# A change to a kernel

A Trainium2 kernel in raw Bass. Each change is traced through the code before it is run; then its result is given, and at the end why.

## The inputs

From the reference program:

~~~python
D_MODEL = 2048
BATCH = 1
SEQ = 256
DEPTH = 1
DEC_BATCH = 8
DEC_SEQ = 1
PAST_LEN = 2048
PAGE_SIZE = 128
GDN_HEADS = 8
GDN_DK = 128
GDN_DV = 128
GDN_CONV = 4
GDN_CHUNK = 64
GDN_QK = GDN_HEADS * GDN_DK
GDN_VW = GDN_HEADS * GDN_DV
CONV_CH = 2 * GDN_QK + GDN_VW
DWA_GROUPS = ((128, 1), (512, 4), (2048, 16))
N_DWA_GROUPS = 3
DWA_HEADS = 4
DWA_DH = 128
DWA_WIDTH = N_DWA_GROUPS * DWA_HEADS * DWA_DH
DWA_BLOCK = 128
ROPE_THETA = 10000.0
D_FF = 5632
N_MOD = 9
NORM_EPS = 1e-6
kernel_name = "hybrid_gdn_dilated_window_decoder_step"
F32 = jnp.float32
~~~

The reference program's inputs, by name, type and shape:

~~~text
x_prompt: float32 [1, 256, 2048]
x_sample: float32 [8, 1, 2048]
state_conv: float32 [1, 8, 3, 3072]
state_delta: float32 [1, 8, 8, 128, 128]
cache_kv_w128: float32 [1, 8, 128, 2, 4, 128]
cache_kv_w512: float32 [1, 8, 512, 2, 4, 128]
cache_kv_w2048: float32 [1, 8, 2048, 2, 4, 128]
c_prompt: float32 [1, 2048]
c_sample: float32 [8, 2048]
w_ada: float32 [1, 2048, 18432]
b_ada: float32 [1, 18432]
norm_ffn1: float32 [1, 2048]
w_ffn1_up: float32 [1, 2048, 11264]
w_ffn1_down: float32 [1, 5632, 2048]
norm_mix: float32 [1, 2048]
w_in: float32 [1, 2048, 12816]
conv_w: float32 [1, 4, 3072]
a_log: float32 [1, 8]
dt_bias: float32 [1, 8]
gdn_norm: float32 [1, 128]
w_proj_a: float32 [1, 1024, 2048]
w_proj_b: float32 [1, 512, 2048]
w_out: float32 [1, 2048, 2048]
norm_ffn2: float32 [1, 2048]
w_ffn2_up: float32 [1, 2048, 11264]
w_ffn2_down: float32 [1, 5632, 2048]
norm_final: float32 [2048]
~~~

## The kernel

This version passes the check below. Parts that the changes do not touch are left out, as marked.

~~~python
from contextlib import ExitStack
import numpy as np
import concourse.bass as bass
from concourse import mybir
F32 = mybir.dt.float32
F32R = mybir.dt.float32r
ALU = mybir.AluOpType
ACT = mybir.ActivationFunctionType
AX = mybir.AxisListType
P = 128
D = 2048
KD = D // P
T = 256
NS = 8
NT = T + NS
# ... lines 16 to 21 left out
MW = 10
# ... lines 23 to 26 left out
S = 4
# ... lines 28 to 32 left out
NCH = T // P
HG = 4
NG = NCH * H // HG
LEVELS = 6
EPS = 1e-6
ROPE_THETA = 10000.0
SCALE = float(P) ** -0.5
PANEL = KD * P
QT = 4
QR = P // QT
AG = 512
ATL = AG // P
RAW = 4
# ... lines 46 to 51 stand in the diff
C_ID, C_ONE, C_INCL, C_CUM, C_M1, C_M1T, C_MT = (P * i for i in range(7))
C_SEL = C_MT + LEVELS * P
CONST_W = C_SEL + MW
R_MASK, R_COS, R_SIN = 0, G * T, G * T + NT
ROT_W = R_SIN + NT
P_BADA = 0
P_GAIN = P_BADA + NADA
P_CONV = P_GAIN + 4 * KD
P_GDN = P_CONV + CT * CW
P_ALOG = P_GDN + 1
P_DT = P_ALOG + 1
P_EPS = P_DT + 1
PAR_W = P_EPS + 1
A0, A1 = 32, 32 + H
class At:
    def __init__(self, base, *terms):
        self.base, self.terms = base, terms
    def __add__(self, k):
        return At(self.base + k, *self.terms)
    def slot(self, n):
        assert all(s % n == 0 for s, _ in self.terms)
        return self.base % n
    def turn(self, n):
        assert all(s % n == 0 for s, _ in self.terms)
        return At(self.base // n, *[(s // n, r) for s, r in self.terms])
    def val(self, times=1):
        v = self.base * times
        for s, r in self.terms:
            v = r * (s * times) + v
        return v
# ... lines 82 to 85 left out
FF_HALF = UP + FF_DOWN
# ... lines 87 to 99 left out
        after = k + 1
# ... lines 101 to 113 left out
G_FIRST, G_ALL = ADA_FIRST // 4, NADA // 4
G_N1 = G_FIRST + 2 * G_FF1_HALF
G_QKV = G_N1 + 1
G_DWA = G_QKV + 5
G_OUT = G_DWA + S
G_N2 = G_OUT + 2
G_FF2 = G_N2 + 1
# ... lines 121 to 123 left out
NB = 5
N_FIRST = NB * KD // 4
S_FF1 = 0
S_QKV = S_FF1 + 2 * FF_HALF
S_BA = S_QKV + CT
# ... lines 129 to 133 left out
S_OUT = S_PB + KD // 2
S_FF2 = S_OUT + KD
N_STATE = HB * P // PANEL
N_CACHE = 2 * G * NS * S * P // PANEL
# ... lines 138 to 141 left out
R_QKV = R_FF1_SECOND + R_FF1_HALF
R_N1 = R_QKV + 2
# ... lines 144 to 148 left out
R_OUT = S_OUT + R3 + N_CACHE
R_FF2 = R_OUT + KD + 4 * (G_N2 - G_OUT)
R_N2 = R_FF2 + 2
# ... lines 152 to 158 left out
A_FF_HALF = UP + KD
A_QKV = A_FF1 + 2 * A_FF_HALF
A_BA = A_QKV + CT
# ... lines 162 to 166 left out
A_OUT = A_PB + KD
A_FF2 = A_OUT + KD
# ... lines 169 to 174 left out
    return sum(x is not None for x in body)
# ... lines 176 to 213 left out
def r_ff2(o):
    return R_FF2 + 4 + o * (FF_HALF + 4 * (G_ALL - G_FF2))
def r_pb(k):
    return At(S_PB + R3 + N_CACHE + k)
def build(nc, t):
    ctx = ExitStack()
    with ctx:
# ... lines 221 to 240 left out
        gain = place("gain", [KD, MW])
        gate = place("gate", [KD, MW])
        srt = place("srt", [NT])
        rs = place("rs", [NT])
        ys = place("ys", [KD, NS])
        smp = place("smp", [KD, NS])
        warm = place("warm", [1])
        pick = place("pick", [2, HG, QR])
        both = place("both", [HG, QR])
# ... lines 250 to 263 left out
        t1 = place("t1", [2, T])
# ... lines 265 to 288 left out
        egs = place("egs", [NS])
# ... lines 290 to 301 left out
        stc = place("stc", [CT, 3, NS], F32, gt_at, gt_at + 4 * KD * NT)
        cn = place("cn", [CT, 3, NS])
        cp = place("cp", [CT, 3])
        cs1 = place("cs1", [CT, NS])
# ... lines 306 to 343 left out
        assert cursor[0] <= small_at + 4 * (2 * KD * MW + 2 * NT + 2 * KD * NS)
# ... lines 345 to 384 left out
        ones = con[:, C_ONE:C_ONE + P]
        eps = par[:, P_EPS:P_EPS + 1]
        acc = ctx.enter_context(nc.psum_tensor("acc", [P, BANKS, 512], F32))
        mp = ctx.enter_context(nc.psum_tensor("mp", [P, 4, 512], F32))
        spill = nc.dram_tensor("spill", (P, KD, NT), F32, kind="Internal").ap()
        def heads(bank):
            return mp[:, bank, :].rearrange("p (h q) -> p h q", h=HG)
        def sem(name):
            return ctx.enter_context(nc.semaphore(name))
# ... lines 394 to 414 left out
        dve_link = sem("dve_link")
        cond_ready = sem("cond_ready")
        ada_rows = sem("ada_rows")
        ada_folded = sem("ada_folded")
        ada_taken = sem("ada_taken")
        block_loaded = [sem(f"block_loaded{i}") for i in range(2)]
        block_lo = sem("block_lo")
        block_gate = sem("block_gate")
        block_hidden = sem("block_hidden")
        h_tile = sem("h_tile")
        sample_gated = sem("sample_gated")
        square_ready = sem("square_ready")
# ... lines 427 to 432 stand in the diff
        hidden_hi = sem("hidden_hi")
        hidden_lo = sem("hidden_lo")
        out_ready = sem("out_ready")
        conv_ready = sem("conv_ready")
        hist_ready = sem("hist_ready")
        conv_silu = sem("conv_silu")
        l2_squares = sem("l2_squares")
        l2_summed = sem("l2_summed")
        row_root = sem("row_root")
        l2_spread = sem("l2_spread")
        l2_done = sem("l2_done")
        row_inverse = sem("row_inverse")
# ... lines 445 to 534 left out
            def link(self, ins):
                ins.then_inc(self.sem, 1)
                self.n += 1
                self.eng.wait_ge(self.sem, self.n)
# ... lines 539 to 542 left out
        def wait_taken(eng, a):
            eng.wait_ge(acc_taken[a.slot(BANKS)], (a.turn(BANKS) + 1).val())
        @block.sync
        def _(sp):
            def load(r, src, width=PANEL, first=False):
                if not first:
                    sp.wait_ge(slot_done[r.slot(RAW)], r.turn(RAW).val())
                sp.dma_start(raw[:, r.slot(RAW), 0:width], src).then_inc(panel_loaded[r.slot(RAW)], 16)
            for k in range(RAW):
                load(At(k), t["ada"][4 * ada_group(0) + k], first=True)
            def load_ada(r, g, p):
                if not whole(g):
                    load(r, t["ada"][4 * ada_group(g) + p])
                    return
                first = 4 * (g - g % ATL) + g % ATL
                sp.wait_ge(slot_done[r.slot(RAW)], r.turn(RAW).val())
                sp.dma_start(raw[:, r.slot(RAW), :].rearrange("p (c x) -> p c x", c=ATL),
                             t["ada"][first:first + 13:4, :, AG * p:AG * p + AG].rearrange("c p x -> p c x"))\
# ... lines 561 to 580 left out
            def body_loads(body, r0, w, w0, g0, i, early=None):
                n, m = count(body), 0
                for k, x in enumerate(body):
# ... lines 584 to 609 left out
            bodies(((QKV_BODY, 1),), R_QKV + 4, t["win"], 0, G_QKV, (G_N1,))
# ... lines 611 to 629 left out
            for k in range(KD // 2):
                r = r_pb(k)
                sp.wait_ge(slot_done[r.slot(RAW)], r.turn(RAW).val())
# ... lines 633 to 636 left out
            for o in range(2):
                ffn(r_ff2(o), t["up2"], t["down2"], o, FF2_PLANS[o], G_FF2, None if o else (G_N2,))
            for part in range(4):
                sp.wait_ge(out_ready, (part + 1) * KD // 4)
# ... lines 641 to 649 left out
        def _(pool):
# ... lines 651 to 663 left out
            nc.gpsimd.tensor_tensor(both[:, :, :], pick[:, 0, :, :], pick[:, 1, :, :], ALU.add)\
              .then_inc(picks_ready, 1)
            pool.wait_ge(x_lo, N_FIRST)
            pool.dma_start(con[:, C_INCL:C_SEL], t["con"][:, C_INCL:C_SEL]).then_inc(masks_loaded, 16)
            pool.wait_ge(x_lo, N_FIRST + KD + 1)
# ... lines 669 to 708 left out
        def _(act):
            ch = Chain(act, act_link)
            def split_hi(s, shift, width=PANEL):
                r = raw_place(s, shift)
                act.wait_ge(panel_loaded[r.slot(RAW)], (r.turn(RAW) + 1).val(16))
# ... lines 714 to 716 left out
            def wide_copy(dst, n):
                r = At(R_STATE + n) if n < N_STATE else r_cache(n - N_STATE)
                act.wait_ge(slot_done[r.slot(RAW)], (r.turn(RAW) + 1).val())
                if n >= 2:
                    act.wait_ge(wide_folded, n - 1)
                act.activation(dst[:, n % 2, :, :], heads(3 * (n % 2)), ACT.Copy).then_inc(wide_copied, 1)
            def done(s):
                act.wait_ge(panel_used, (s + 1).val())
            def copy_rows(g, r):
                if not ends(g):
                    return
                act.wait_ge(slot_done[r.slot(RAW)], (r.turn(RAW) + 1).val())
                if g:
# ... lines 730 to 737 stand in the diff
                    act.wait_ge(square_added, 2 + k)
                    act.activation(sq[:, k % 2, :], h[:, k, :], ACT.Square).then_inc(square_ready, 1)
            def norm_group(j):
                act.wait_ge(norm_ready, NB * j + 2)
                act.activation(xhi[:, 4 * j:4 * j + 4, T:NT], smp[:, 4 * j:4 * j + 4, :], ACT.Copy).then_inc(x_hi, 1)
                for q in range(4):
                    k = 4 * j + q
                    act.wait_ge(norm_ready, NB * j + q + 2)
                    act.activation(xhi[:, k, 0:T], t1[:, k % 2, :], ACT.Identity,
                                   bias=mod[:, SH1 + k, 0:1]).then_inc(x_hi, 1)
            def tile_square(buf, n, t0, q, i, stride=4):
                act.wait_ge(h_tile, seq(t0 + q + 1, stride, i).val())
                act.wait_ge(square_added, seq((KD + 2) * n + 2 + q, stride, i).val())
                k = slice(stride * i + q, stride * i + q + 1) if isinstance(i, int) else bass.ds(i * stride + q, 1)
                act.activation(buf[:, q % 2:q % 2 + 1, :], h[:, k, :], ACT.Square).then_inc(square_ready, 1)
            def ready_root():
                act.activation(warm[:, :], par[:, P_EPS:P_EPS + 1], ACT.Sqrt)
            def norm(n, shift, g, r):
                q0 = N_FIRST + (n - 1) * (KD + 1)
                act.wait_ge(norm_ready, q0 + 1)
                act.activation(xhi[:, :, T:NT], smp[:, :, :], ACT.Copy).then_inc(x_hi, 1)
                for k in range(KD):
                    act.wait_ge(norm_ready, q0 + k + 2)
                    act.activation(xhi[:, k, 0:T], t1[:, k % 2, :], ACT.Identity,
                                   bias=mod[:, shift + k, 0:1]).then_inc(x_hi, 1)
# ... lines 763 to 766 left out
            def ffn(n, o, s0, r0, a0, plan, g0, last, begin=(0, 0, 0)):
                for body, rounds, p, r, g in stretches(plan, begin):
                    per, raws = count(body), len(body)
                    def one_round(i):
                        for u in range(per // 2):
                            s = seq(s0 + p + 2 * u, per, i)
                            a = seq(a0 + p + 2 * u, per, i)
# ... lines 774 to 790 left out
                sd = s0 + UP
# ... lines 792 to 816 left out
            act.activation(warm[:, :], cin[:, 0, 0:1], ACT.Sqrt, scale=0.0)
# ... lines 818 to 861 left out
            norm(1, SHM, G_N1, R_N1)
            for x in range(CT):
                split_hi(At(S_QKV + x + 2), At(R_QKV + 4 + spot(QKV_BODY, x + 2)))
                for grp, k in closed_behind(QKV_BODY, x, G_QKV):
                    copy_rows(grp, At(R_QKV + 4 + k))
# ... lines 867 to 899 left out
            act.activation(gr[:, :], mp[:, 0, 0:NT], ACT.Sqrt, bias=eps).then_inc(row_root, 1)
# ... lines 901 to 905 left out
            act.activation(w1[0:H, :], ba[0:H, :], ACT.Exp, scale=-1.0).then_inc(gate_exp, 1)
# ... lines 907 to 909 left out
            act.activation(w1[A0:A1, :], w1[A0:A1, :], ACT.Ln, bias=con[A0:A1, C_ONE:C_ONE + 1])\
# ... lines 911 to 927 left out
            for g in range(NG):
# ... lines 929 to 933 left out
                act.activation(bD[:, :, :], bR[:, :, :], ACT.Exp, scale=-1.0).then_inc(decay_ready, 1)
# ... lines 935 to 1000 left out
            def take_v(sl, g):
# ... lines 1002 to 1007 left out
                act.activation(svn[:, g, :].rearrange("p (b h) -> p b h", b=NS)[:, :, sl],
# ... lines 1009 to 1014 left out
            def exp_scores(sl, b):
                x = sm1 if b else sm0
                act.wait_ge(max_ready, 2 * sl + b + 1)
                act.activation(x[:, :, :], x[:, :, :], ACT.Exp, scale=SCALE, bias=sml[:, b, 1:2],
                               accum_out=sml[:, b, 2:3]).then_inc(exp_ready, 1)
            def bank_tiles(bank):
                return mp[:, bank, 0:G * P].rearrange("p (h q) -> p h q", q=P)
# ... lines 1022 to 1036 left out
            for sl in range(S):
                for j in range(2 * G):
                    swap(sl, j)
                    if sl == 0 and j == 2:
                        act.wait_ge(o_summed, 1)
                        act.activation(ogr[:, :], mp[:, 1, 0:NT], ACT.Sqrt, scale=1.0 / P, bias=eps)\
# ... lines 1043 to 1059 left out
            for k in range(KD):
# ... lines 1061 to 1076 left out
                if k == 9:
                    act.wait_ge(sample_soft, 1)
                    act.activation(sE[0:SB, :], sL[0:SB, :], ACT.Exp, scale=SCALE, bias=ssm[0:SB, 1:2],
# ... lines 1080 to 1098 left out
            norm(2, SH2, G_N2, R_N2)
            for o in range(2):
                ffn(1, o, S_FF2 + o * FF_HALF, r_ff2(o), A_FF2 + o * A_FF_HALF, FF2_PLANS[o], G_FF2, o == 1)
        @block.vector
        def _(dve):
# ... lines 1104 to 1116 left out
            def take_ada(g):
# ... lines 1118 to 1121 left out
                q = 4 * (ada_group(g) + 1 - n)
                bias = par[:, P_BADA + q:P_BADA + q + ATL * n].unsqueeze(2).to_broadcast([P, ATL * n, MW])
                turned = mp[:, 3, :].rearrange("p (t c m) -> p t c m", t=ATL, c=QT)[:, :, :, 0:MW]
                if whole(g):
                    v.tensor_tensor(mod[:, q:q + ATL * n, :].rearrange("p (c t) m -> p c t m", t=ATL),
                                    turned.rearrange("p t c m -> p c t m"),
                                    bias.rearrange("p (c t) m -> p c t m", t=ATL), ALU.add).then_inc(ada_taken, 1)
                    return
                ch.link(v.tensor_reduce(mod[:, q:q + ATL, :], turned.rearrange("p t c m -> p t m c"), AX.X, ALU.add))
                v.tensor_tensor(mod[:, q:q + ATL, :], mod[:, q:q + ATL, :], bias, ALU.add).then_inc(ada_taken, 1)
            for k in range(BANKS):
                dve.sem_inc(acc_taken[k], 1)
# ... lines 1134 to 1152 stand in the diff
                dve.wait_ge(ada_taken, 2 * j + 2)
                v.tensor_tensor(smp[:, b, :], smp[:, b, :], mod[:, SH1 + 4 * j:SH1 + 4 * j + 4, 1:1 + NS], ALU.add)\
                 .then_inc(norm_ready, 1)
                dve.wait_ge(x_hi, NB * j + 1)
                v.tensor_tensor(xlo[:, b, T:NT], smp[:, b, :], xhi[:, b, T:NT].bitcast(F32), ALU.subtract)\
                 .then_inc(x_lo, 1)
                for q in range(4):
                    k = 4 * j + q
                    if q < 3:
                        scaled(q + 1)
                    dve.wait_ge(norm_ready, NB * j + q + 2)
                    dve.wait_ge(x_hi, NB * j + q + 2)
                    v.scalar_tensor_tensor(xlo[:, k, 0:T], t1[:, k % 2, :], mod[:, SH1 + k, 0:1],
                                           xhi[:, k, 0:T].bitcast(F32), ALU.add, ALU.subtract)\
                     .then_inc(x_lo, 1)
            def norm(n, shift, scale):
                q0 = N_FIRST + (n - 1) * (KD + 1)
                dve.wait_ge(ada_taken, units((G_FIRST, G_N1, G_N2)[n]))
# ... lines 1171 to 1187 stand in the diff
                v.tensor_tensor(xlo[:, :, T:NT], smp[:, :, :], xhi[:, :, T:NT].bitcast(F32), ALU.subtract)\
                 .then_inc(x_lo, 1)
                for k in range(KD):
                    if k + 1 < KD:
                        scaled(k + 1)
                    dve.wait_ge(norm_ready, q0 + k + 2)
                    dve.wait_ge(x_hi, q0 + k + 2)
                    v.scalar_tensor_tensor(xlo[:, k, 0:T], t1[:, k % 2, :], mod[:, shift + k, 0:1],
                                           xhi[:, k, 0:T].bitcast(F32), ALU.add, ALU.subtract)\
                     .then_inc(x_lo, 1)
            def set_gate(part, factor, groups=G_ALL):
                dve.wait_ge(ada_taken, units(groups))
                ch.link(v.tensor_scalar(gate[:, :, :], mod[:, part:part + KD, :], factor, None, ALU.mult))
            def take_sublayer(s, a, m0, i, stride, t0):
# ... lines 1202 to 1204 left out
                v.tensor_tensor(ys[:, m, :], acc[:, b, T:NT], gate[:, m, 1:1 + NS], ALU.mult)\
# ... lines 1206 to 1208 left out
                v.scalar_tensor_tensor(h[:, m, 0:T], acc[:, b, 0:T], gt, h[:, m, 0:T],
                                       ALU.mult, ALU.add).then_inc(acc_taken[a.slot(BANKS)], 1)
                dve.wait_ge(sample_gated, seq(t0 + m0 + 1, stride, i).val())
                v.tensor_tensor(h[:, m, T:NT], h[:, m, T:NT], ys[:, m, :], ALU.add).then_inc(h_tile, 1)
            def clear_squares(buf, total):
                v.memset(buf[:, 1, :], 0.0).then_inc(square_added, 1)
                v.memset(total[:, :], 0.0).then_inc(square_added, 1)
            def add_square(buf, total, n, q, i, stride=4):
# ... lines 1217 to 1219 left out
                v.tensor_tensor(total[:, :], total[:, :], buf[:, b, :], ALU.add).then_inc(square_added, 1)
            def ffn(n, o, s0, r0, a0, plan, g0, last, gt, begin=(0, 0, 0)):
                for body, rounds, p, r, g in stretches(plan, begin):
                    per, raws = count(body), len(body)
                    def one_round(i):
                        for u in range(per // 2):
                            s = seq(s0 + p + 2 * u, per, i)
                            a = seq(a0 + p + 2 * u, per, i)
# ... lines 1228 to 1248 left out
                sd, ad = s0 + UP, a0 + UP
# ... lines 1250 to 1261 left out
                                    add_square(sq, sacc, 3 if n else 1, q, i)
                                take_sublayer(seq(sd + 2 * q + 1, 8, i), seq(ad + q, 4, i), q, i, 4, t0)
                            if not (stop and q == 3):
                                split_lo(seq(sd + 2 + 2 * q + k, 8, i), shift, DOWN * P if q < 3 else PANEL)
                with dve.Fori(0, 3 if last else 4) as i:
                    down(i, False)
                if last:
                    down(3, True)
                own_taken(ad + KD - 1)
                dve.wait_ge(h_tile, t0 + KD)
            clear_squares(sq, sacc)
            for k in range(KD):
# ... lines 1274 to 1283 stand in the diff
                    split_lo(At(S_FF1 + s), At(r_start(s)))
                    return
                dve.wait_ge(hi_done, s + 1)
                v.tensor_tensor(wlo[:, s % 2, :], blk[:, s % 2, :], whi[:, s % 2, :].bitcast(F32), ALU.subtract)\
                 .then_inc(block_lo, 1)
            def block_taken(b):
                ph, m = divmod(b, BLK)
                a = At(A_BLK + BLK * b)
                if ph:
                    done(At(S_FF1 + b))
                    for w in (0, 2, 1, 3) if ph == QT - 1 else range(BLK):
                        part = (part_u if w % 2 else part_g)[:, 2 * m + w // 2, :]
                        v.tensor_tensor(part, acc[:, (a + w).slot(BANKS), 0:NT], part, ALU.add)\
# ... lines 1297 to 1326 left out
            take_ada(G_N1)
            def tap(j):
                return par[:, P_CONV + j * CT:P_CONV + (j + 1) * CT]
            for x in range(CT):
                s, a = At(S_QKV + x), At(A_QKV + x)
                split_lo(s + 2, At(R_QKV + 4 + spot(QKV_BODY, x + 2)))
# ... lines 1333 to 1338 left out
                for d in range(1, CW):
                    ins = v.scalar_tensor_tensor(C[:, c, d:T], acc[:, b, 0:T - d], w(CW - 1 - d),
                                                 C[:, c, d:T], ALU.mult, ALU.add)
# ... lines 1342 to 1352 left out
            ch.link(v.tensor_tensor(new, cs1[:, :, :], tap(CW - 1).unsqueeze(2).to_broadcast([P, CT, NS]), ALU.mult))
            for j in range(CW - 1):
                ch.link(v.tensor_tensor(cs1[:, :, :], stc[:, :, j, :],
                                        tap(j).unsqueeze(2).to_broadcast([P, CT, NS]), ALU.mult))
                ins = v.tensor_tensor(new, new, cs1[:, :, :], ALU.add)
# ... lines 1358 to 1365 left out
            ch.link(v.tensor_scalar(ba[A0:A1, :], ba[A0:A1, :], par[A0:A1, P_DT:P_DT + 1], None, ALU.add))
# ... lines 1367 to 1370 left out
            v.reciprocal(gi[:, :], gr[:, :]).then_inc(row_inverse, 1)
# ... lines 1372 to 1381 left out
            ch.link(v.tensor_scalar(w1[0:H, :], w1[0:H, :], 1.0, None, ALU.add))
            ch.link(v.reciprocal(gb[0:H, :], w1[0:H, :]))
            dve.wait_ge(gate_exp, 2)
            ch.link(v.scalar_tensor_tensor(gb[A0:A1, :], ba[A0:A1, :], 0.0, w1[A0:A1, :], ALU.max, ALU.add))
# ... lines 1386 to 1388 left out
            v.tensor_tensor(dgb[0:H, 0, :].rearrange("p (h b) -> p h b", h=H),
                            gb[0:H, T:NT].unsqueeze(1).to_broadcast([H, H, NS]),
                            ident[0:H, 0:H].unsqueeze(2).to_broadcast([H, H, NS]), ALU.mult)
            dve.wait_ge(gate_exp, 3)
            v.tensor_tensor(dgb[A0:A1, 1, :].rearrange("p (h b) -> p h b", h=H),
                            egs[A0:A1, :].unsqueeze(1).to_broadcast([H, H, NS]),
                            ident[A0:A1, A0:A1].unsqueeze(2).to_broadcast([H, H, NS]), ALU.mult)
# ... lines 1396 to 1416 left out
            def mask(col):
                return con[:, col:col + P].unsqueeze(1).to_broadcast([P, HG, P])
            for g in range(NG):
# ... lines 1420 to 1423 left out
                for j, hd in enumerate(hs):
# ... lines 1425 to 1431 left out
                for j, hd in enumerate(hs):
# ... lines 1433 to 1438 left out
                for j, hd in enumerate(hs):
# ... lines 1440 to 1450 left out
                for j, hd in enumerate(hs):
# ... lines 1452 to 1469 left out
                if n:
                    dve.wait_ge(ks_ready, g + 1 - H // HG)
                    for j, hd in enumerate(hs):
                        ins = v.scalar_tensor_tensor(bR[:, j, :], heads(3)[:, j, :], nbE[:, n, hd:hd + 1],
                                                     bR[:, j, :], ALU.mult, ALU.add)
# ... lines 1475 to 1479 left out
                else:
                    for j, hd in enumerate(hs):
                        ins = v.scalar_tensor_tensor(St[:, hd, :], St[:, hd, :], eL[:, n, hd:hd + 1],
                                                     heads(2)[:, j, :], ALU.mult, ALU.add)
# ... lines 1484 to 1486 left out
            for w, first in enumerate((H, 0)):
                v.tensor_copy(kq[:, :, w, :].rearrange("p j (a b) -> p j a b", b=NS),
                              C[:, first:first + H, T:NT].rearrange("p (j a) b -> p j a b", j=N_STATE))
# ... lines 1490 to 1518 left out
            v.tensor_tensor(oT[:, :, T:NT], hb(vd[:, :]), kqs[:, :, 1].rearrange("p (h b) -> p h b", h=H), ALU.add)\
# ... lines 1520 to 1523 left out
            ch.link(v.tensor_reduce(sel[:, :], ident.rearrange("p (q x) -> p x q", q=QT)[:, 0:HG * HG, :],
                                    AX.X, ALU.add))
            for u in range(HG + 1):
                if u < HG:
                    if u >= 2:
                        dve.wait_ge(outer_ready, u - 1)
                    v.tensor_tensor(dd[:, u % 2, :, :], drow[:, :].unsqueeze(1).to_broadcast([P, HG, P]),
                                    sel[:, HG * u:HG * u + HG].unsqueeze(2).to_broadcast([P, HG, P]),
# ... lines 1532 to 1534 left out
                for b in range(HG * (u - 1), HG * u) if u else ():
                    dve.wait_ge(state_loaded[u - 1], 32)
                    dve.wait_ge(outer_ready, u)
                    for j in range(HG):
                        col = HG * b + j
                        st = tbuf[b // 2][:, b % 2, j, :]
                        ins = v.scalar_tensor_tensor(st, st, row3[:, 1, col:col + 1], heads(b % 4)[:, j, :],
                                                     ALU.mult, ALU.add)
# ... lines 1543 to 1554 left out
            def bh(x):
                return x.rearrange("p g (b h) -> p g b h", b=NS)
            def rope(sl, j):
# ... lines 1558 to 1568 left out
                v.tensor_tensor(dst, rc[:, j % 2, :], rw2[:, j % 2, :], ALU.add).then_inc(rope_ready, 1)
# ... lines 1570 to 1576 left out
            def scores_max(sl, b):
# ... lines 1578 to 1582 left out
                if b:
                    v.tensor_tensor(x[:, 0:2, :], mp[:, 1, :].rearrange("p (g k) -> p g k", k=T), masks[:, 0:2, :],
                                    ALU.add)
                    ch.link(v.tensor_tensor(x[:, 2, :], mp[:, 2, 0:T], masks[:, 2, :], ALU.add))
                else:
                    ch.link(v.tensor_tensor(x[:, :, :], mp[:, 0, 0:G * P].rearrange("p (g k) -> p g k", k=P),
                                            masks[:, :, P:T], ALU.add))
                ch.link(v.tensor_reduce(sml[:, b, 0:1], x[:, :, :], AX.XY, ALU.max))
                v.tensor_scalar(sml[:, b, 1:2], sml[:, b, 0:1], -SCALE, None, ALU.mult).then_inc(max_ready, 1)
            def scale_probs(sl, b):
                x = sm1 if b else sm0
                dve.wait_ge(exp_ready, 2 * sl + b + 1)
                ch.link(v.reciprocal(sml[:, b, 3:4], sml[:, b, 2:3]))
# ... lines 1596 to 1602 left out
            for sl in range(S):
                for j in range(2 * G):
                    rope(sl, j)
                    if sl == 0 and j == 2:
                        dve.wait_ge(row_root, 2)
                        v.reciprocal(ogi[:, :], ogr[:, :]).then_inc(row_inverse, 1)
# ... lines 1609 to 1627 left out
            def mix():
# ... lines 1629 to 1631 left out
                ch.link(v.tensor_tensor(sa[:, 0, :], sv[:, 0, :], sv[:, 1, :], ALU.add))
                ch.link(v.tensor_tensor(sa[:, 1, :], sa[:, 0, :], sv[:, 2, :], ALU.add))
                v.tensor_tensor(oB[:, :, T:NT].rearrange("p h b -> p b h"),
                                sa[:, 1, :].rearrange("p (b h) -> p b h", b=NS),
                                mp[:, 2, 0:SB].rearrange("p (b h) -> p b h", b=NS), ALU.add).then_inc(mixed, 1)
# ... lines 1637 to 1640 left out
            for k in range(KD):
# ... lines 1642 to 1660 left out
                if k == 9:
                    dve.wait_ge(sexp_ready, 1)
                    ch.link(v.reciprocal(ssm[0:SB, 3:4], ssm[0:SB, 2:3]))
# ... lines 1664 to 1676 left out
            for k in range(KD // 2):
# ... lines 1678 to 1695 left out
                v.tensor_tensor(mgd[:, 2:4, :], mgd[:, 0:2, :], both_gates[:, q:q + 3:2, :], ALU.add)\
# ... lines 1697 to 1700 left out
            set_gate(GTM, 1.0, (GTM + KD) // 4)
            clear_squares(sqo, sacco)
            dve.wait_ge(h_loaded, 16)
            for x in range(KD):
                add_square(sqo, sacco, 2, x, 0)
                take_sublayer(At(S_OUT + x), At(A_OUT + x), x, 0, KD, T_OUT)
                split_lo(At(S_OUT + x + 2), At(R_OUT + spot(OUT_BODY, x + 2)))
                for grp, _ in closed_behind(OUT_BODY, x - 1, G_OUT):
                    take_ada(grp)
            own_taken(A_FF2 - 1)
            dve.wait_ge(h_tile, T_OUT + KD)
            norm(2, SH2, SC2)
# ... lines 1713 to 1723 stand in the diff
            def turn(dst, src, n=P):
                return nc.tensor.transpose(dst, src, ident[0:n, 0:n])
            def fresh(a):
                pe.wait_ge(acc_taken[a.slot(BANKS)], a.turn(BANKS).val())
            def panel(s, shift, sums):
                r = raw_place(s, shift)
                b = s.slot(SPLIT)
                pe.wait_ge(hi_done, (s + 1).val())
                tile = 0
                for dst, xs, starts, ends in sums:
                    for k, (xh, xl) in enumerate(xs):
                        w = whi[:, b, (tile + k) * P:(tile + k + 1) * P]
# ... lines 1736 to 1738 left out
                pe.wait_ge(slot_done[r.slot(RAW)], (r.turn(RAW) + 1).val())
                tile = 0
                for dst, xs, starts, ends in sums:
                    for k, (xh, _) in enumerate(xs):
# ... lines 1743 to 1746 left out
            def duo(s, r0, a, made, ready, ks):
                for j in range(2 if ks[0] == 0 else 0):
# ... lines 1749 to 1751 left out
                    pe.wait_ge(slot_done[r.slot(RAW)], (r.turn(RAW) + 1).val())
                for k in ks:
                    pe.wait_ge(made, ready(k))
# ... lines 1755 to 1763 left out
            def walk(s, r, a, made, ready):
# ... lines 1765 to 1767 left out
                for ks in (range(KD - 2), range(KD - 2, KD)):
                    for k in ks:
                        xh, xl = xs[k]
                        pe.wait_ge(made, ready(k))
# ... lines 1772 to 1774 left out
                    if ks[0] == 0:
                        pe.wait_ge(slot_done[r.slot(RAW)], (r.turn(RAW) + 1).val())
# ... lines 1777 to 1779 left out
            def wide_sums(r, n, cols):
                pe.wait_ge(panel_loaded[r.slot(RAW)], (r.turn(RAW) + 1).val(16))
# ... lines 1782 to 1791 left out
            def ada(p, g, r):
                pe.wait_ge(panel_loaded[r.slot(RAW)], (r.turn(RAW) + 1).val(16))
                begins = p == 0 and (not whole(g) or g % ATL == 0)
                if begins and g:
                    pe.wait_ge(ada_rows, units(g))
                for j in range(QT):
                    k = QT * (g % ATL) + p if whole(g) else QT * p + j
                    last = mm(mp[QR * j:QR * (j + 1), 2, :], csl[:, k, :], raw[:, r.slot(RAW), j * AG:(j + 1) * AG],
                              start=begins, stop=p == KD // QT - 1 and ends(g))
                last.then_inc(slot_done[r.slot(RAW)], 1)
            def fold(g):
                if not ends(g):
                    return
                pe.wait_ge(ada_rows, units(g + 1))
                if g:
                    pe.wait_ge(ada_taken, units(g))
                for c in range(ATL):
                    last = turn(mp[:, 3, c * P:(c + 1) * P], arow[:, c * P:(c + 1) * P])
                last.then_inc(ada_folded, 1)
            def full(s, shift, a, rows):
# ... lines 1812 to 1821 stand in the diff
                    if x is None:
                        ada(m % 4, g0 + m // 4, At(r0 + k))
                        m += 1
                        if m % 4 == 0:
                            closed.append(g0 + m // 4 - 1)
                        continue
                    if begun and x == 0:
                        begun()
                    elif not (begun and x == 1):
                        full(seq(s0 + x, n, i), seq(r0 + k, len(body), i), seq(a0 + x, n, i), xs)
# ... lines 1832 to 1841 stand in the diff
                    ada(3, g, At(r + 5))
                    duo(At(s0), At(r), At(a0), x_lo, ready, range(10, KD))
                    fold(g)
                return begun
            def ffn(n, o, s0, r0, a0, plan, g0, begun=None, begin=(0, 0, 0)):
                for body, rounds, p, r, g in stretches(plan, begin):
                    if rounds == 1:
                        panels(body, s0 + p, r0 + r, a0 + p, g0 + g, 0, begun)
                    else:
                        with pe.Fori(0, rounds) as i:
                            panels(body, s0 + p, r0 + r, a0 + p, 0, i)
                pe.wait_ge(hidden_lo, (2 * n + o) * HALF + DOWN)
                sd, ad = s0 + UP, a0 + UP
# ... lines 1855 to 1891 left out
                if between is not None:
                    early(between)
                pe.wait_ge(block_lo, b + 1)
                for w in range(BLK):
                    for k in range(QT):
                        last = mm(to(a + w), wlo[:, c, (QT * w + k) * P:(QT * w + k + 1) * P], xs[QT * ph + k][0],
                                  start=False, stop=k == QT - 1)
                last.then_inc(panel_used, 1)
            def early(k):
                ada(k % 4, k // 4, At(k))
            pe.wait_ge(cond_ready, 1)
            for k in range(4):
                early(k)
# ... lines 1905 to 1910 stand in the diff
            for k in range(8, AHEAD - 1):
                early(k)
            for b in range(NBLK):
                block(b, 2 + b // 2 if b % 2 else None, None if b else AHEAD - 1)
                if b < NBLK - 1:
                    for k in range(AHEAD + 2 * b, AHEAD + 2 * b + 2):
                        early(k)
            for o in range(2):
# ... lines 1919 to 1925 stand in the diff
                          start=i == 0, stop=i == n // QT - 1)
            def spread(dst, one, hi, lo, c):
                row = QR * (c % QT) + c // QT
                pick_row = one[:, row:row + 1].to_broadcast([P, P])
                mm(dst, pick_row, hi[:, :], start=True, stop=False)
                return mm(dst, pick_row, lo[:, :], start=False, stop=True)
            full(At(S_BA), R1, At(A_BA), xs)
            full(At(S_Z), R1, At(A_Z), xs)
            full(At(S_Z + 1), R1, At(A_Z + 1), xs)
            pe.wait_ge(ada_taken, units(G_DWA))
            pe.wait_ge(hot_ready, 1)
            for c in range(2 * H):
# ... lines 1938 to 1940 left out
            def l2_spreads(first):
                pe.wait_ge(row_lo, 1)
                for c in range(first, first + 4):
# ... lines 1944 to 1951 left out
            for n in range(NCH):
                last = turn(mp[:, 1, 64 * n:64 * n + 40], gb[0:40, n * P:(n + 1) * P], 40)
# ... lines 1954 to 1957 left out
            for w, m in enumerate((con[:, C_CUM:C_CUM + P], ones)):
# ... lines 1959 to 1967 left out
            def gate_sixths():
                for q in range(2 * KD):
# ... lines 1970 to 1973 left out
                    for k, (xh, xl) in enumerate(xs):
# ... lines 1975 to 1979 left out
                    pe.wait_ge(slot_done[r.slot(RAW)], (r.turn(RAW) + 1).val())
                    for k, (xh, _) in enumerate(xs):
# ... lines 1982 to 1993 left out
            for g in range(NG):
# ... lines 1995 to 1999 left out
                for j, hd in enumerate(hs):
                    last = turn(heads(0)[:, j, :], cG[:, n, hd:hd + 1].to_broadcast([P, P]))
# ... lines 2002 to 2004 left out
                for j, hd in enumerate(hs):
# ... lines 2006 to 2009 left out
                for j, hd in enumerate(hs):
                    last = mm(heads(2)[:, j, :], C[:, hd, cols], C[:, H + hd, cols], start=True, stop=True)
                last.then_inc(qkp_ready, 1)
                for j, hd in enumerate(hs):
                    last = turn(heads(3)[:, j, :], C[:, H + hd, cols])
# ... lines 2015 to 2017 left out
                for j in range(HG):
                    last = turn(heads(1)[:, j, :], bA[:, j, :])
# ... lines 2020 to 2022 left out
                for j in range(HG):
                    last = turn(heads(2)[:, j, :], bQ[:, j, :])
                last.then_inc(qkt_turned, 1)
                pe.wait_ge(kdec_ready, g + 1)
                for j, hd in enumerate(hs):
                    last = turn(heads(3)[:, j, :], C[:, 2 * H + hd, cols])
                last.then_inc(vt_turned, 1)
                fill(7)
                for lv in range(LEVELS):
# ... lines 2032 to 2044 left out
                    if lv < LEVELS - 1:
                        fill(2)
                        pe.wait_ge(xt_ready, g * (LEVELS - 1) + lv + 1)
                        for j in range(HG):
                            last = turn(heads(1)[:, j, :], bXT[:, j, :])
                        last.then_inc(x_turned, 1)
                        fill(1)
                if n:
                    for j, hd in enumerate(hs):
# ... lines 2054 to 2064 left out
                for j, hd in enumerate(hs):
# ... lines 2066 to 2090 left out
            mm(mp[:, 1, 0:HB], ones[0:H, :], dgb[0:H, 0, :], start=True, stop=True)
            mm(mp[:, 1, HB:2 * HB], ones, kdq[:, :], start=True, stop=True)
            turn(mp[:, 0, 0:P], kc[:, :]).then_inc(rows_turned, 1)
            fill(2)
            state_fold(N_STATE - 1)
            mm(mp[:, 3, 0:HB], ones[A0:A1, :], dgb[A0:A1, 1, :], start=True, stop=True).then_inc(rows_ready, 1)
            fill(4)
            pe.wait_ge(delta_ready, 1)
            turn(mp[:, 3, 0:P], dlp[:, :]).then_inc(rows_turned, 1)
# ... lines 2100 to 2111 left out
            def v_turn(sl):
                for b in range(2):
# ... lines 2114 to 2116 left out
                    for g in range(G):
                        last = turn(mp[:, 0 if b else 3, g * P:(g + 1) * P], vs[:, g, b * P:(b + 1) * P])
# ... lines 2119 to 2143 left out
            def probs_turn(sl):
                pe.wait_ge(probs_ready, 2 * sl + 1)
                for g in range(G):
                    last = turn(mp[:, 0, g * P:(g + 1) * P], sm0[:, g, :])
                last.then_inc(pt_turned, 1)
                pe.wait_ge(probs_ready, 2 * sl + 2)
                for kb in range(2):
                    for g in range(G):
                        last = turn(mp[:, 1 + kb, g * P:(g + 1) * P], sm1[:, g, kb * P:(kb + 1) * P])
# ... lines 2153 to 2159 left out
            for sl in range(S):
                for j in range(SLOT):
                    p = SLOT * sl + j
                    full(At(S_DWA + p), r_dwa(p), At(A_DWA + p), xs)
                    if 2 <= j < 6:
                        if sl and j == 2:
                            pe.wait_ge(ob_copied, sl)
                        ada(j - 2, G_DWA + sl, r_dwa(p) + 1)
# ... lines 2168 to 2203 left out
            for k in range(KD):
# ... lines 2205 to 2214 left out
                if k == 11:
                    pe.wait_ge(sample_soft, 3)
                    for g in range(G):
                        mm(mp[:, 1, g * SB:(g + 1) * SB], ones[0:SB, :], sdg[0:SB, g, :], start=True, stop=True)
# ... lines 2219 to 2228 left out
                if k == 8:
                    key_fold(N_CACHE // 2 - 1)
                    for g in range(G):
                        last = mm(mp[0:SB, 2, g:g + 1], sqk[:, g, :], ones[:, 0:1], start=True, stop=True)
                    last.then_inc(srow_ready, 1)
                if k == 10:
                    pe.wait_ge(sample_soft, 2)
                    for g in range(G):
                        last = turn(mp[:, 0, g * SB:(g + 1) * SB], sE[0:SB, g * P:(g + 1) * P], SB)
                    last.then_inc(spt_turned, 1)
            pe.wait_ge(mix_lo, 1)
            bs = [(bhi[:, q, :], blo[:, q, :]) for q in range(S)]
            for k in range(KD // 2):
                a = At(A_PB + 2 * k)
                fresh(a)
                fresh(a + 1)
                panel(At(S_PB + k), r_pb(k), [(to(a), bs, True, True), (to(a + 1), bs, True, True)])
            def first_out():
                walk(At(S_OUT), At(R_OUT), At(A_OUT), merged_lo, lambda k: k // 2 + 1)
# ... lines 2248 to 2257 stand in the diff
    def put(col, m):
        con[:, col:col + P] = m
    def level(s):
        return (i // (2 * s) == j // (2 * s)) & (i // s % 2 == 1) & (j // s % 2 == 0)
    put(C_ID, i == j)
    put(C_ONE, 1.0)
    con[:, C_SEL:C_SEL + MW] = np.arange(P)[:, None] % QR == np.arange(MW)
    put(C_INCL, i >= j)
    put(C_CUM, i <= j)
    put(C_M1, level(1))
    put(C_M1T, level(1).T)
    for lv in range(LEVELS):
# ... lines 2270 to 2273 left out
    for g, dil in enumerate(DILATION):
# ... lines 2275 to 2278 left out
    pos = np.concatenate([np.arange(T), np.full(NS, PAST)]).astype(np.float32)
# ... lines 2280 to 2283 left out
def kernel(**inputs):
# ... lines 2285 to 2304 left out
    cond = np.zeros((QR, D), f4)
    cond[0], cond[1:1 + NS] = x["c_prompt"][0], x["c_sample"]
    w_in = x["w_in"][0]
    at = np.cumsum([0, CT * P, H * P, H, H, GS * P, GS * P, GS * P, D, D])
    part = [w_in[:, at[i]:at[i + 1]] for i in range(9)]
    ba = np.zeros((D, P), f4)
# ... lines 2311 to 2313 left out
    for i, name in enumerate(("norm_ffn1", "norm_mix", "norm_ffn2", "norm_final")):
# ... lines 2315 to 2328 left out
    arrays = dict(
        x=tokens.reshape(NT, KD, P).transpose(2, 1, 0), c=cond.reshape(QR, KD, P).transpose(2, 1, 0),
        par=par, con=con, rot=rot, ada=ada_panels(x["w_ada"][0]),
# ... lines 2332 to 2336 left out
        stc=x["state_conv"][0].reshape(NS, 3, CT, P).transpose(3, 2, 1, 0),
        state=state, cache=np.concatenate(cache_k + cache_v),
    )
    outs = dict(y=(P, KD, NT), conv_p=(P, CT, 3), conv_s=(P, CT, 3, NS), delta_p=(P, H, P),
# ... lines 2341 to 2351 left out
    y = r["y"].transpose(2, 1, 0).reshape(NT, D)
    kv_p, kv_s = [], []
    kv = np.stack([r["k"], r["v"]]).reshape(2, P, G, S, NT).transpose(4, 0, 2, 3, 1)
    for g, win in enumerate(WINDOW):
# ... lines 2356 to 2358 left out
    conv_s = r["conv_s"].transpose(3, 2, 1, 0).reshape(1, NS, 3, CT * P)
    delta_p = r["delta_p"].transpose(1, 0, 2)[None, None]
    delta_s = r["delta_s"].reshape(N_STATE, P, 16, P).transpose(1, 0, 2, 3).reshape(P, H, NS, P).transpose(2, 1, 0, 3)
# ... lines 2362 to 2364 left out
~~~

## The check

Each version is built for the chip and then run in the instruction-level simulator with its race detector on. The run must end, and the outputs must be finite and agree with the reference within bounds. A version can fail by a data race, a semaphore race, a deadlock, NaN or inf, wrong values, a read of memory that it has not written, or a refusal by the build. The simulator fills memory that was never written with NaN and refuses most reads of bytes that still belong to an earlier tile.

## Change 1, to the kernel above

~~~diff
--- before.py
+++ after.py
@@ -46,6 +46,8 @@
 SPLIT = 2
 BANKS = 4
 PROJ = H + S
+TOKENS = (0, P, NT - P)
+SUMS = NT + 16
 NEG = -1.0e30
 SB = S * NS
 HB = H * NS
@@ -427,6 +429,9 @@
         square_added = sem("square_added")
         square_summed = sem("square_summed")
         root_ready = sem("root_ready")
+        sums_added = sem("sums_added")
+        inverse_ready_t = sem("inverse_ready_t")
+        root_spread = sem("root_spread")
         norm_ready = sem("norm_ready")
         x_hi = sem("x_hi")
         x_lo = sem("x_lo")
@@ -730,8 +735,8 @@
                     act.wait_ge(ada_folded, units(g))
                 act.activation(arow[:, :], mp[:, 2, :], ACT.Copy).then_inc(ada_rows, 1)
             def root(n):
-                act.wait_ge(square_summed, n)
-                act.activation(srt[:, :], mp[:, 0, 0:NT], ACT.Sqrt, scale=1.0 / D, bias=eps)\
+                act.wait_ge(sums_added, n // 2)
+                act.activation(srt[:, 0:3], rs[:, 8:11], ACT.Sqrt, scale=1.0 / D, bias=eps)\
                    .then_inc(root_ready, 1)
             def squares():
                 for k in range(KD):
@@ -1134,19 +1139,26 @@
             def own_taken(a_last):
                 for k in range(BANKS):
                     wait_taken(dve, At(a_last - k))
+            def inverse_root(n):
+                dve.wait_ge(square_summed, 2 * n + 1)
+                ch.link(v.tensor_copy(rs[:, 4:7], mp[:, 0, SUMS:SUMS + 3]))
+                dve.wait_ge(square_summed, 2 * n + 2)
+                v.tensor_tensor(rs[:, 8:11], mp[:, 0, SUMS + 4:SUMS + 7], rs[:, 4:7], ALU.add).then_inc(sums_added, 1)
+                dve.wait_ge(root_ready, n + 1)
+                v.reciprocal(rs[:, 0:3], srt[:, 0:3]).then_inc(inverse_ready_t, 1)
             def norm_group(j):
                 b = slice(4 * j, 4 * j + 4)
                 g = par[:, P_GAIN + 4 * j:P_GAIN + 4 * j + 4].unsqueeze(2).to_broadcast([P, 4, MW])
                 v.scalar_tensor_tensor(gain[:, b, :], mod[:, SC1 + 4 * j:SC1 + 4 * j + 4, :], 1.0, g,
                                        ALU.add, ALU.mult)
                 ch.link(v.tensor_tensor(smp[:, b, :], h[:, b, T:NT],
-                                        rs[:, T:NT].unsqueeze(1).to_broadcast([P, 4, NS]), ALU.mult))
+                                        mp[:, 0, T:NT].unsqueeze(1).to_broadcast([P, 4, NS]), ALU.mult))
                 ch.link(v.tensor_tensor(smp[:, b, :], smp[:, b, :], gain[:, b, 1:1 + NS], ALU.mult))
                 def scaled(q):
                     k = 4 * j + q
                     if k >= 2:
                         dve.wait_ge(x_lo, NB * ((k - 2) // 4) + (k - 2) % 4 + 2)
-                    v.scalar_tensor_tensor(t1[:, k % 2, :], h[:, k, 0:T], gain[:, k, 0:1], rs[:, 0:T],
+                    v.scalar_tensor_tensor(t1[:, k % 2, :], h[:, k, 0:T], gain[:, k, 0:1], mp[:, 0, 0:T],
                                            ALU.mult, ALU.mult).then_inc(norm_ready, 1)
                 scaled(0)
                 take_ada(2 * j + 1)
@@ -1171,17 +1183,17 @@
                 g = par[:, P_GAIN + n * KD:P_GAIN + (n + 1) * KD].unsqueeze(2).to_broadcast([P, KD, MW])
                 ch.link(v.scalar_tensor_tensor(gain[:, :, :], mod[:, scale:scale + KD, :], 1.0, g,
                                                ALU.add, ALU.mult))
-                dve.wait_ge(root_ready, n + 1)
-                ch.link(v.reciprocal(rs[:, :], srt[:, :]))
+                inverse_root(n)
+                dve.wait_ge(root_spread, n + 1)
                 ch.link(v.tensor_tensor(smp[:, :, :], h[:, :, T:NT],
-                                        rs[:, T:NT].unsqueeze(1).to_broadcast([P, KD, NS]), ALU.mult))
+                                        mp[:, 0, T:NT].unsqueeze(1).to_broadcast([P, KD, NS]), ALU.mult))
                 ch.link(v.tensor_tensor(smp[:, :, :], smp[:, :, :], gain[:, :, 1:1 + NS], ALU.mult))
                 v.tensor_tensor(smp[:, :, :], smp[:, :, :], mod[:, shift:shift + KD, 1:1 + NS], ALU.add)\
                  .then_inc(norm_ready, 1)
                 def scaled(k):
                     if k >= 2:
                         dve.wait_ge(x_lo, q0 + k)
-                    v.scalar_tensor_tensor(t1[:, k % 2, :], h[:, k, 0:T], gain[:, k, 0:1], rs[:, 0:T],
+                    v.scalar_tensor_tensor(t1[:, k % 2, :], h[:, k, 0:T], gain[:, k, 0:1], mp[:, 0, 0:T],
                                            ALU.mult, ALU.mult).then_inc(norm_ready, 1)
                 scaled(0)
                 dve.wait_ge(x_hi, q0 + 1)
@@ -1274,10 +1286,10 @@
                 add_square(sq, sacc, 0, k, 0)
             dve.wait_ge(x_loaded, 16)
             dve.wait_ge(small_loaded, 48)
-            dve.wait_ge(root_ready, 1)
-            ch.link(v.reciprocal(rs[:, :], srt[:, :]))
+            inverse_root(0)
             take_ada(0)
             dve.wait_ge(ada_taken, 1)
+            dve.wait_ge(root_spread, 1)
             norm_group(0)
             def start_lo(s):
                 if s >= NBLK:
@@ -1713,11 +1725,11 @@
             take_ada(G_N2)
             for o in range(2):
                 ffn(1, o, S_FF2 + o * FF_HALF, r_ff2(o), A_FF2 + o * A_FF_HALF, FF2_PLANS[o], G_FF2, o == 1, GT2)
-            dve.wait_ge(root_ready, 4)
-            ch.link(v.reciprocal(rs[:, :], srt[:, :]))
+            inverse_root(3)
+            dve.wait_ge(root_spread, 4)
             for k in range(KD):
                 v.scalar_tensor_tensor(out[:, k, :], h[:, k, :], par[:, P_GAIN + 3 * KD + k:P_GAIN + 3 * KD + k + 1],
-                                       rs[:, :], ALU.mult, ALU.mult).then_inc(out_ready, 1)
+                                       mp[:, 0, 0:NT], ALU.mult, ALU.mult).then_inc(out_ready, 1)
         @block.tensor
         def _(pe):
             mm = nc.tensor.matmul
@@ -1812,10 +1824,20 @@
                 fresh(a)
                 panel(s, shift, [(to(a), rows, True, True)])
             def total_squares(buf, total, n):
+                def token_sums(src, col):
+                    for c, first in enumerate(TOKENS):
+                        last = mm(mp[:, 0, col + c:col + c + 1], src[:, first:first + P], ones[:, 0:1],
+                                  start=True, stop=True)
+                    last.then_inc(square_summed, 1)
                 pe.wait_ge(square_added, (KD + 2) * (n + 1))
-                mm(mp[:, 0, 0:NT], ones, total[:, :], start=True, stop=False).then_inc(square_summed, 1)
+                token_sums(total, SUMS)
                 pe.wait_ge(square_ready, KD * (n + 1))
-                mm(mp[:, 0, 0:NT], ones, buf[:, 1, :], start=False, stop=True).then_inc(square_summed, 1)
+                token_sums(buf[:, 1, :], SUMS + 4)
+            def spread_root(n):
+                pe.wait_ge(inverse_ready_t, n + 1)
+                for c, first in enumerate(TOKENS):
+                    last = turn(mp[:, 0, first:first + P], rs[:, c:c + 1].to_broadcast([P, P]))
+                last.then_inc(root_spread, 1)
             def panels(body, s0, r0, a0, g0, i, begun=None):
                 m, n, closed = 0, count(body), []
                 for x, k in worked(body):
@@ -1832,10 +1854,11 @@
                     for g in closed:
                         fold(g)
                     closed = []
-            def walked(s0, a0, r, ready, g):
+            def walked(s0, a0, r, ready, g, n):
                 def begun():
-                    for m in range(2):
-                        ada(m, g, At(r + 2 + m))
+                    ada(0, g, At(r + 2))
+                    spread_root(n)
+                    ada(1, g, At(r + 3))
                     duo(At(s0), At(r), At(a0), x_lo, ready, range(0, 5))
                     ada(2, g, At(r + 4))
                     duo(At(s0), At(r), At(a0), x_lo, ready, range(5, 10))
@@ -1905,6 +1928,7 @@
             pe.wait_ge(small_loaded, 48)
             total_squares(sq, sacc, 0)
             fold(0)
+            spread_root(0)
             for k in range(4, 8):
                 early(k)
             fold(1)
@@ -1919,7 +1943,7 @@
                 ffn(0, o, S_FF1 + o * FF_HALF, R_FF1_SECOND if o else R_FF1, A_FF1 + o * A_FF_HALF,
                     FF1_PLANS[o], G_FIRST + o * G_FF1_HALF, None, FF1_BEGIN[o])
             panels(QKV_BODY, S_QKV, R_QKV + 4, A_QKV, G_QKV, 0,
-                   walked(S_QKV, A_QKV, R_QKV, lambda k: N_FIRST + k + 2, G_N1))
+                   walked(S_QKV, A_QKV, R_QKV, lambda k: N_FIRST + k + 2, G_N1, 1))
             def strip_sums(bank, c, n, src):
                 q, i = c % QT, c // QT
                 return mm(mp[QR * q:QR * (q + 1), bank, 0:NT], hot[:, QR - 1 - i:2 * QR - 1 - i], src,
@@ -2248,10 +2272,11 @@
                 full(At(S_OUT + 1), At(R_OUT + 1), At(A_OUT + 1), xs)
             panels(OUT_BODY, S_OUT, R_OUT, A_OUT, G_OUT, 0, first_out)
             total_squares(sqo, sacco, 2)
-            begun = walked(S_FF2, A_FF2, R_FF2, lambda k: N_FIRST + KD + 1 + k + 2, G_N2)
+            begun = walked(S_FF2, A_FF2, R_FF2, lambda k: N_FIRST + KD + 1 + k + 2, G_N2, 2)
             for o in range(2):
                 ffn(1, o, S_FF2 + o * FF_HALF, r_ff2(o), A_FF2 + o * A_FF_HALF, FF2_PLANS[o], G_FF2,
                     None if o else begun)
+            spread_root(3)
 def constants():
     i, j = np.indices((P, P))
     con = np.zeros((P, CONST_W), np.float32)
~~~

### Trace

1. The hunks in order.
   - Constants: `TOKENS = (0, P, NT - P)` is (0, 128, 136). `SUMS = NT + 16` is 280.
   - Three new semaphores: `sums_added`, `inverse_ready_t`, `root_spread`.
   - ScalarE `root(n)` now waits `sums_added` at `n // 2` and reads `rs[:, 8:11]` into `srt[:, 0:3]`.
   - VectorE gains `inverse_root(n)`, which reads `mp` bank 0 columns 280..282 and 284..286 and writes `rs` 4:7, 8:11 and 0:3.
   - `norm_group`, `norm` and the final loop read the spread inverse root from `mp[:, 0, ...]` instead of `rs`.
   - The norm entry points call `inverse_root` and wait on `root_spread`.
   - TensorE `total_squares` now makes two sets of three one-column matmuls in bank 0. `spread_root` writes bank 0 columns 0..263 by transposes.
   - `walked` takes `n` and spreads between `ada(0)` and `ada(1)`. Further calls are `spread_root(0)` after `fold(0)` and `spread_root(3)` at the end.

2. Shapes of the sums. `mm(mp[:, 0, col + c:col + c + 1], src[:, first:first + P], ones[:, 0:1], ...)` computes `lhsT.T @ rhs`, a [128,1] column whose row m is the sum over partitions of `src[:, first + m]`. The last slice is 136..263, which is exactly NT = 264. Columns used are 280,281,282 and 284,285,286, inside the 512 of a bank. Each matmul starts and stops its own group, so clearing the bank's written-bits loses no partial sum; data stay. A one-column product with `ones[:, 0:1]` already stands in the sample-row code. Legal and arithmetically right.

3. Shape of the spread. `turn(mp[:, 0, first:first + P], rs[:, c:c + 1].to_broadcast([P, P]))` gives out[j, p] = `rs[p, c]`: every partition receives the token row. The same broadcast operand is used with `cG`. Columns 136..255 are written twice with the same value, by one engine whose matmuls complete in program order. Columns 0..263 are all written before `last.then_inc(root_spread, 1)`.

4. Operand rules on VectorE. Do any new instructions take two PSUM tensor inputs? `tensor_tensor(rs[:, 8:11], mp[...], rs[:, 4:7])` has one. `scalar_tensor_tensor(t1, h, gain, mp[:, 0, 0:T])` has one, with `gain` a pointer scalar in SBUF. The `smp` products and the final `out` products also have one. The limit of one is kept.

5. Semaphore counts. `square_summed` rises by 2 per `total_squares`: 2, 4, 6, 8. `inverse_root(n)` waits 2n+1 and 2n+2, so 1/2, 3/4, 5/6, 7/8. `sums_added` rises once per call, reaching 1 to 4. The calls of `root` are left out; with the old waits on even counts, `n // 2` gives 1 to 4. `inverse_ready_t` and `root_spread` match `n + 1`.

6. Is there a cycle at n = 0? TensorE does both sets of sums, then `fold(0)`, then waits `inverse_ready_t`. VectorE's chain needs only the sums and ScalarE's root. `fold(0)` needs the row copy by ScalarE, which needs TensorE work already issued. VectorE reaches `take_ada(0)` after the reciprocal and before `root_spread`, so `fold(0)` and the spread both suffice. No cycle in the printed lines.

7. Is there one at n = 1, 2? `begun` does `ada(0, g, ...)`, then the spread, before the first `duo` waiting on `x_lo`. The spread needs VectorE at `inverse_root(n)`, which comes before the norm's wait on `root_spread`. `ada(0)` stood ahead of the `x_lo` waits before too, so it gains no need of the norm. At n = 3 the spread follows the last `ffn`, and VectorE's final loop waits for 4. The order is acyclic.

8. `rs` reuse. `rs[:, 4:7]` is read only after `ch.link`. ScalarE reads 8:11 after `sums_added`; VectorE then waits `root_ready` before writing 0:3. TensorE's read of 0:3 for n ends before `root_spread` reaches n+1, which VectorE awaits before going on to the next norm. No overlap.

9. Bank 0 between the engines at the sums. The lines on TensorE are `token_sums(total, SUMS)`, then `pe.wait_ge(square_ready, KD * (n + 1))`, then `token_sums(buf[:, 1, :], SUMS + 4)`. On VectorE: `dve.wait_ge(square_summed, 2 * n + 1)`, then `v.tensor_copy(rs[:, 4:7], mp[:, 0, SUMS:SUMS + 3])`. The first set raises `square_summed` to 1 for n = 0. That releases VectorE's copy out of bank 0, all 128 partitions. Does anything hold TensorE's second set until that copy is done?

10. Testing it: the only wait in between is `square_ready` at 16. ScalarE raises it from `squares()`, whose last trip, k = 15, waits `square_added` at 17. That count arrives before the last add, which takes `square_added` to the 18 that TensorE awaits. So the sixteenth square runs alongside the last add, and `square_ready` depends on nothing VectorE does after `square_summed`. No later VectorE increment is awaited by TensorE before its second set. For n = 1 to 3 the printed waits have the same form.

11. The addresses differ (280..282 read, 284..286 written) but bank and quadrants are the same. The Trainium skill's PSUM page says that a TensorE write and a VectorE read of one bank and quadrant at once collide even at disjoint columns, and that waits must guard by bank. In time the pair is close: the semaphore that starts the copy fires just as TensorE is free to issue the next three matmuls. The old code read bank 0 only in `root`, which waited for the even count, after both matmuls.

12. The other bank 0 accesses. The add of the second set waits 2n+2, and TensorE's next bank 0 write there is the spread, which needs `inverse_ready_t`, after the add. The spread's reads in `norm` precede the `x_lo` increments; TensorE meanwhile uses bank 2 for `ada`, bank 3 for `fold` and `acc` for panels. `total_squares` for the next n waits `square_added` increments issued later on VectorE. These are ordered as far as printed.

13. Weighing. Arithmetic, operand rules, counts and waits hold. One pair is unordered: VectorE's first copy from bank 0 against TensorE's second set of sums into bank 0, recurring at every norm. The forecast is a PSUM bank conflict, first met at n = 0. The doubt is whether the detector judges by bank or by bytes; by bytes alone the version would pass.

Verdict before the run: it fails with a data race (chance of passing: 30 in 100).

### Result

The version failed with a data race.

~~~text
PsumBankConflict: PSUM bank conflict (core 0): DVE READ(mp) and the earlier PE WRITE(mp) both use PSUM bank 4, partitions 0-31, and nothing orders them: the earlier instruction is PE instruction #22 and engine DVE is only synchronized with PE instructions through #19.
Prior Instruction I-7653 :  PE Matmult out=[dt.float32@mp_set+286:[[2048, 128], [1, 1]]] in=[dt.float32@con_57_set+128:[[1546, 128], [1, 1]], dt.float32@sq_76_set+400:[[528, 128], [1, 128]]] start_tensor_calc=True stop_tensor_calc=True tile_size=(128, 128) tile_position=(0, 0)  update:S[square_summed]++1
Current Instruction I-3952 : DVE TensorCopy wait:S[square_summed]>=1 out=[dt.float32@rs_61_set+4:[[264, 128], [1, 3]]] in=[dt.float32@mp_set+280:[[2048, 128], [1, 3]]]  update:S[dve_link]++1
~~~

## Trying a fix

Steps 9 to 11 found it: PE #22 is the second set's last matmul, at column 286; the DVE copy from column 280 waits `square_summed` >= 1, covering PE only through #19. Waiting `2 * n + 2` before the copy mends every norm; other printed bank 0 pairs wait.

~~~diff
--- before.py
+++ after.py
@@ -1141,7 +1141,6 @@
                     wait_taken(dve, At(a_last - k))
             def inverse_root(n):
-                dve.wait_ge(square_summed, 2 * n + 1)
+                dve.wait_ge(square_summed, 2 * n + 2)
                 ch.link(v.tensor_copy(rs[:, 4:7], mp[:, 0, SUMS:SUMS + 3]))
-                dve.wait_ge(square_summed, 2 * n + 2)
                 v.tensor_tensor(rs[:, 8:11], mp[:, 0, SUMS + 4:SUMS + 7], rs[:, 4:7], ALU.add).then_inc(sums_added, 1)
                 dve.wait_ge(root_ready, n + 1)
~~~

Both sets of sums end before VectorE touches bank 0, and TensorE's next write there, the spread, waits for `inverse_ready_t`, raised after both reads. The count 2n+2 is reached without VectorE's help after this wait, so no cycle arises. The remaining risk is a fault that the first one hid: `root` now waits for VectorE inside the norm, and its calls on ScalarE are left out. That seems less likely than a pass. Chance of passing: 82 in 100.

The patched version passed the check.

The pass confirms that holding the copy until `2 * n + 2` removes the conflict at every norm of the simulated run, and the check found no second fault there; it was not run on a chip. The patch cures the fault. It gives up the overlap of the first copy with TensorE's second set. TensorE waiting for that copy before its second set would be another place, untested.

## Why change 1 failed

The deciding rule is the PSUM page's in the Trainium skill: a TensorE write and a VectorE read need a wait between them by bank and quadrant, not by column. Before the change the sums were read by ScalarE's `root` behind its `square_summed` wait; the count it was called with is left out. Where the two overlap in time on a chip, the collision can raise an error, and the read mostly returns wrong data.

The trace in hindsight. The forecast was right. Steps 9 to 11 decided it.

Two steps are false as worded. Step 11, "read bank 0 only in `root`": `act.activation(gr[:, :], mp[:, 0, 0:NT], ACT.Sqrt, bias=eps)` reads it too; the statement holds for the sums of squares alone. Step 12, "The spread's reads in `norm` precede the `x_lo` increments": the sample read and `scaled(0)` precede them all, but `scaled(1)` comes after the first `x_lo` increment, and `scaled(k)` from `k >= 2` on waits for `x_lo` at `q0 + k`. Each of these reads precedes only the increment for `k - 1` and the later ones.

Step 5's counts for `root` and step 11's "even count" rest on calls left out. Step 10's square-against-add order rests partly on left-out lines of `add_square`.

Step 13's doubt is settled: the detector judges by bank and partitions. The failing run stopped at one conflict, so its recurrence at later norms was not shown; the patched version ran through every norm without one.

To carry over. When work in one PSUM bank is split into signalled parts, check that the engine released by the first signal does not read or write a quadrant of that bank while another engine may still access it for the second part. Different columns of one bank do not separate them; different quadrants or different banks do.
